# A change to a kernel

A Trainium2 kernel in Tile. Each change is traced through the code before it is run; then its result is given, and at the end why.

## The inputs

From the reference program:

~~~python
D_MODEL = 1024
BATCH = 1
SEQ = 256
DEPTH = 1
N_META = 16
BLOCK = 128
PAD_FRONT = BLOCK - N_META
HEAD_DIM = 64
FOX_HEADS = 8
SWA_Q_HEADS = 8
SWA_KV_HEADS = 2
WINDOW = 128
N_BUCKETS = 32
MAX_DISTANCE = 128
D_FF = 2816
EPS = 1e-6
NEG = -1e30
FORGET_BIAS_INIT = 2.0
FOX_W = FOX_HEADS * HEAD_DIM
SWA_QW = SWA_Q_HEADS * HEAD_DIM
SWA_KVW = SWA_KV_HEADS * HEAD_DIM
D_IN = 3 * FOX_W + FOX_HEADS + SWA_QW + 2 * SWA_KVW + 2 * D_MODEL
DEPTH_2 = 2
N_MIXERS = 2
N_A = (DEPTH_2 + 1) // 2
N_B = DEPTH_2 // 2
CHUNK = 128
A_WIDTH = D_MODEL
A_GROUPS = 8
A_GROUP_DIM = A_WIDTH // A_GROUPS
N_HEADS = 8
HEAD_DIM_2 = D_MODEL // N_HEADS // 2
V_HEAD_DIM = 2 * HEAD_DIM_2
QK_WIDTH = N_HEADS * 2 * HEAD_DIM_2
V_WIDTH = N_HEADS * V_HEAD_DIM
Q_BLOCK = 128
ROT_DIM = HEAD_DIM_2 // 4
ROPE_THETA = 500000.0
D_FF_2 = 4 * D_MODEL
PLE_DIM = 256
MAX_POS_OFFSET = 4096
RMS_EPS = 1e-6
LN_EPS = 1e-5
SUBLN_EPS = 1e-5
_drawn_inputs = setup_inputs
def setup_inputs(seed=0):
    out = dict(first_inputs(seed))
    for name, value in second_inputs(seed + 1).items():
        if name != "x":
            out[name + "_2"] = value
    return out
def setup_inputs(seed=0):
    import zlib
    import numpy as np
    out = dict(_drawn_inputs(seed))
    spreads = {}
    factors = {'forget_bias': 28.88,
     'fox_q_norm': 3.124,
     'fox_k_norm': 3.106,
     'swa_q_norm': 5.824,
     'swa_k_norm': 6.53,
     'swa_sinks': 8.0,
     'g_ple_pre_2': 4.957,
     'a_ln_g_2': 3.549,
     'a_ln_b_2': 7.77,
     'b_lam_q1_2': 8.0,
     'b_lam_k1_2': 4.471,
     'b_lam_q2_2': 8.0,
     'b_subln_g_2': 2.701,
     'ple_b_gate_2': 25.636}
    for name, (base, spread) in spreads.items():
        noise = np.random.default_rng([zlib.crc32(name.encode()), seed]).standard_normal(out[name].shape)
        drawn = base * np.exp(spread * noise) if base else spread * noise
        out[name] = __import__('jax').numpy.asarray(drawn.astype(out[name].dtype))
    for name, factor in factors.items():
        out[name] = (out[name] * factor).astype(out[name].dtype)
    return out
~~~

## The kernel

This version passes the check below. Parts that the changes do not touch are left out, as marked.

~~~python
import math
from collections import deque
from contextlib import ExitStack
import numpy as np
import concourse.bass as bass
import concourse.tile as tile
from concourse import mybir
from concourse._compat import with_exitstack
F32 = mybir.dt.float32
F32R = mybir.dt.float32r
I32 = mybir.dt.int32
ACT = mybir.ActivationFunctionType
ALU = mybir.AluOpType
PSUM = bass.MemoryType.PSUM
D = 1024
KD = 8
T = 272
M0 = 16
S = 256
# ... lines 20 to 25 stand in the diff
OH0 = 271
OH1 = 383
OHL = OH0 + OH1
TOK3 = [(0, 128), (128, 128), (256, 16)]
TOK2 = [(0, 128), (128, 128)]
PC = {}
def _pcols():
    n = 0
    for name in ["ffn1_norm", "mix_norm", "ffn2_norm"]:
        PC[name] = n
        n += 8
    for name in ["g_mix_pre", "g_mix_post", "g_ffn_pre", "g_ffn_post", "g_ple_pre", "g_ple_post", "ple_b_gate"]:
        for i in range(2):
            PC[name, i] = n
            n += 8
    for name in ["fox_q_norm", "fox_k_norm", "swa_q_norm", "swa_k_norm", "forget_bias", "subln_g"]:
        PC[name] = n
        n += 1
    for name, w in [("swa_sinks", 8), ("lam_q", 2), ("lam_k", 2), ("w_fa", 64)]:
        PC[name] = n
        n += w
    PC["end"] = n
_pcols()
CC = {"ident": 0, "ones": 128, "bones": 256, "mask": 258, "tril": 530, "invf": 658, "sgn": 659, "end": 660}
def _constants():
    c = np.zeros((128, CC["end"]), np.float32)
# ... lines 52 to 81 left out
def kernel_body(ctx, tc, hT_in, w_in_all, par_in, cst_in, oh_in, tab_in, pT_in, pos_in,
                           ln_in, wsT_in, out, plan, upto=99):
    nc = tc.nc
    PEe, V, A, G = nc.tensor, nc.vector, nc.scalar, nc.gpsimd
    perm = ctx.enter_context(tc.tile_pool(name="perm", bufs=1))
# ... lines 87 to 107 left out
    def prep_hi(u, n=1, dst=None):
        if u < n_units:
            h = dst if dst is not None else whl_p.tile([128, 1024], F32R, name="wh", tag="wh", bufs=LOOK + 3)
            for c in parts(n):
                A.activation(out=h[:, c], in_=stage[u][:, c], func=ACT.Copy)
            whi[u] = h
    def prep_lo(u, n=1, dst=None):
        if u < n_units:
            l = dst if dst is not None else whl_p.tile([128, 1024], F32R, name="wl", tag="wl", bufs=LOOK + 2)
# ... lines 117 to 133 left out
    side = []
    def start(gen):
        s = [0, gen, False]
        side.append(s)
        return s
    def step(s):
        try:
            s[0] = next(s[1])
            if s[0] is None:
                s[0] = 1
        except StopIteration:
            s[2] = True
            side.remove(s)
    def pump():
        for s in list(side):
# ... lines 149 to 151 left out
    def drain(s=None):
        if s is None:
            while side:
                for x in list(side):
                    if not x[2]:
                        step(x)
        else:
            while not s[2]:
                step(s)
# ... lines 161 to 177 left out
    def gemm(name, groups, K, rhs, ncol, evac, spare=0, extra=(), keep=1):
        held, out, nb = [], [], 0
        extra = dict(extra)
        def take(g, ps):
            stages = [evac(m, ps[i][:, 0:ncol]) or [] for i, m in enumerate(g)]
            for j in range(max(len(x) for x in stages) - keep):
                for x in stages:
                    if j < len(x) - keep:
                        x[j]()
            for f in held:
                f()
            held[:] = [x[j] for j in range(-keep, 0) for x in stages if x]
            if len(g) > 1:
                while held:
                    held.pop(0)()
        late = spare > 0
        for n, g in enumerate(groups):
            ps = []
            for i in range(len(g)):
                if i >= 4 or (len(g) == 1 and spare):
                    spare -= len(g) == 1
                    ps.append(aux("o"))
                else:
                    ps.append(mmps())
            for k in range(K):
                xh, xl = rhs(k)
                for i, m in enumerate(g):
                    if extra.get(nb) == "calm":
                        st["look"] = 1
                    elif nb in extra:
                        ahead(extra[nb])
                    nb += 1
                    wh, wl = block(name, k, m)
                    mm3(ps[i][:, 0:ncol], wh, wl, xh, xl, k == 0, k == K - 1)
            out.append((g, ps))
            if n or not late:
                for o in out:
                    take(*o)
                out = []
        for f in held:
            f()
# ... lines 219 to 235 left out
    load(0, FIRST)
    nc.sync.dma_start(out=hT[:, 1:4], in_=hv[:, 1:4])
    load(1)
    nc.sync.dma_start(out=hT[:, 4:6], in_=hv[:, 4:6])
    load(2)
    nc.sync.dma_start(out=hT[:, 6:8], in_=hv[:, 6:8])
    for u in range(3, NST):
        load(u)
    nc.sync.dma_start(out=cst, in_=cst_in)
    ident = C("ident", 128)
    ones = C("ones", 128)
    nhalf = perm.tile([128, 32], F32, name="nhalf")
    G.memset(nhalf, -0.5)
    scrap = perm.tile([128, 1], F32, name="scrap")
    def split_x(src, gcol, hi, lo):
        A.activation(out=hi, in_=src, func=ACT.Copy, scale=gcol)
        V.scalar_tensor_tensor(out=lo, in0=src, scalar=gcol, in1=hi.bitcast(F32), op0=ALU.mult, op1=ALU.subtract)
    def split_hi(src, hi):
        A.activation(out=hi, in_=src, func=ACT.Copy)
    def split_lo(src, hi, lo):
        V.tensor_tensor(out=lo, in0=src, in1=hi.bitcast(F32), op=ALU.subtract)
    def split(src, hi, lo):
        split_hi(src, hi)
        split_lo(src, hi, lo)
    def split_xh(src, gcol, hi):
        A.activation(out=hi, in_=src, func=ACT.Copy, scale=gcol)
    def split_xl(src, gcol, hi, lo):
        V.scalar_tensor_tensor(out=lo, in0=src, scalar=gcol, in1=hi.bitcast(F32), op0=ALU.mult, op1=ALU.subtract)
    def touch(func):
        A.activation(out=scrap, in_=nhalf[:, 0:1], func=func)
    class Sq:
        def __init__(self, ncol, sep=1):
            self.n, self.ncol, self.s, self.sep = 0, ncol, [], sep
        def square(self, src, s=None):
            s = s if s is not None else tt([128, self.ncol], "acc" if self.n == 0 else "sq", bufs=2 if self.n == 0 else 4)
            A.activation(out=s, in_=src, func=ACT.Square)
            if self.n == 0:
                self.acc = s
            self.s.append(s)
            self.n += 1
        def accum(self, i):
            if 0 < i < KD - self.sep:
                V.tensor_tensor(out=self.acc, in0=self.acc, in1=self.s[i], op=ALU.add)
        def later(self):
            for i in range(1, KD - self.sep):
                self.accum(i)
                yield 2
        def add(self, src):
            self.square(src)
            self.accum(self.n - 1)
    res = {}
    def norm_gen(sq, ncol, eps, waits, copy=True):
        toks = TOK3 if ncol == T else TOK2
        if waits[0]:
            yield waits[0]
        sa, sb = aux("t"), aux("s")
        one = sq.sep == 0
        st = [sa[:, 0:1], sa[:, 1:2] if one else sb[:, 0:1], sb[:, 1:2]]
        def stat(b, src, first, last):
# ... lines 295 to 297 left out
        for x in parts[:-1]:
            stat(0, x, x is parts[0], False)
            stat(1, x, x is parts[0], False)
        if waits[1]:
            yield waits[1]
# ... lines 303 to 305 left out
        if ncol == T:
            for x in parts:
                stat(2, x, x is parts[0], x is parts[-1])
# ... lines 309 to 311 left out
        G.tensor_tensor(out=r[:, 0:2], in0=r[:, 0:2], in1=nhalf[:, 0:2], op=ALU.pow)
        if ncol == T:
            G.tensor_tensor(out=r[0:16, 2:3], in0=r[0:16, 2:3], in1=nhalf[0:16, 0:1], op=ALU.pow)
        res["r"] = r
        if waits[2]:
            yield waits[2]
# ... lines 318 to 321 left out
        if copy:
            R = tt([128, T], "R")
            A.activation(out=R[:, 0:ncol], in_=rp[:, 0:ncol], func=ACT.Copy)
# ... lines 325 to 328 left out
    def xr(c0, ncol):
        h, l = xt["h"], xt["l"]
        return lambda k: (h[:, k, c0:c0 + ncol], l[:, k, c0:c0 + ncol])
    def resid(c0, gnext, sq):
        def f(m, ps):
            h = hT[:, m, c0:]
            hi, lo, g = xt["h"][:, m, c0:], xt["l"][:, m, c0:], P(gnext, m)
# ... lines 336 to 344 left out
    def finish(c0=M0):
        for k in range(KD):
            nc.sync.dma_start(out=out[k * 128:(k + 1) * 128, :], in_=hT[:, k, c0:c0 + S])
    sch = ctx.enter_context(tc.manual_schedule())
    touch(ACT.Silu)
# ... lines 350 to 372 left out
    def first_squares():
        for k in range(KD - SQ0, KD):
            square_x(k)
            yield 1
    start(first_squares())
    def swiglu(tag, ncol, sq, gnext, after):
# ... lines 379 to 384 left out
        def evac(m, ps):
            drain(rg)
# ... lines 387 to 389 left out
            if m < FF:
                pend[m] = t
                return [lambda: A.activation(out=t, in_=t, func=ACT.Silu), lambda: None]
# ... lines 393 to 397 left out
        touch(ACT.Silu)
        gemm(tag + "_w_in", [[0, FF, 1, FF + 1]] + [[m] for j in range(2, FF) for m in (j, FF + j)],
             KD, xr(c0, ncol), ncol, evac, 2)
# ... lines 401 to 403 left out
        gemm(tag + "_w_out", [[m] for m in range(KD)], FF,
             lambda k: (ah[k // per][:, k % per], al[k // per][:, k % per]), ncol, resid(c0, gnext, sq2))
# ... lines 406 to 408 left out
    def bias_vectors():
# ... lines 410 to 416 left out
        yield 24
        e = big.tile([8, OHL], F32, name="eb", tag="ep")
        for c0, n in ((0, OH0), (OH0, OH1)):
            ps = aux("t")
            PEe.matmul(ps[0:8, 0:n], lhsT=tab, rhs=oh[:, c0:c0 + n], start=True, stop=True)
            A.activation(out=e[:, c0:c0 + n], in_=ps[0:8, 0:n], func=ACT.Copy)
            yield 3
# ... lines 424 to 427 left out
        yield 3
        le = tt([128, 2], "le", bufs=1)
        A.activation(out=le, in_=ps[:, 0:2], func=ACT.Exp)
        yield 8
# ... lines 432 to 438 left out
    if upto == 1:
        return finish()
# ... lines 441 to 451 left out
    def mixer(sq, gnext):
        rg = start(norm_gen(sq, T, EPS, WAITS['mix']))
        x = xr(0, T)
        xs = xr(M0, S)
        s0 = big.tile([128, 1744], F32, name="s0", tag="slot0")
        kn = s0[:, 0:1088].rearrange("p (k t) -> p k t", k=4)
        kbn = s0[:, 1088:1360]
        vbn = s0[:, 1360:1744].rearrange("p (k t) -> p k t", k=3)
        qn = slot(1, [128, 4, T], F32, "qn")
        vn = slot(2, [128, 3, 512], F32, "vn")
        gate = [slot(3, [128, 8, S], F32, "ga"), slot(4, [128, 8, S], F32, "gb")]
        of = slot(5, [128, 2, 4, S], F32R, "of")
        osw = slot(6, [128, 2, 4, S], F32R, "osw")
        sb = [slot(7, [128, 4, 416], F32, "sb"), big.tile([128, 4, 416], F32, name="sbf", tag="f")]
        qbn = big.tile([128, 4, T], F32, name="qbn", tag="ep")
        hnk = big.tile([16, 4, T], F32R, name="hnk", tag="pT")
        nck = hnk[0:8, 2:4]
        def evac_R(ps, out):
            V.tensor_tensor(out=out, in0=ps, in1=res["R"][:, T - ps.shape[1]:], op=ALU.mult)
        class HeadNorm:
            def __init__(self):
                self.dst, self.g, self.sp = [], [], None
            def add(self, ps, dst, gcol):
                drain(rg)
                evac_R(ps, dst)
                s = ta([128, T], "hsq")
                A.activation(out=s, in_=dst, func=ACT.Square)
                self.dst.append(dst)
# ... lines 480 to 486 stand in the diff
                    o = self.rows * b + 2 * i
                    PEe.matmul(self.sp[0:n, o:o + 2], lhsT=s[:, c0:c0 + n], rhs=C("bones", 2), start=True, stop=True)
            def gen(self):
                r = self.rows
                m = tt([128, 48], "hm", bufs=1)
                for n, o, c in ((128, 0, 2 * r), (16, 2 * r, r)):
# ... lines 493 to 499 stand in the diff
                hh = hnk[:, 0:2]
                split(ph[0:r, 0:T], hh[0:r, 0], hh[0:r, 1])
                yield 4
                for i, (dst, g) in enumerate(zip(self.dst, self.g)):
                    pb = aux("o")
                    e = sel[0:r, 128 * i:128 * i + 128]
                    PEe.matmul(pb[:, 0:T], lhsT=e, rhs=hh[0:r, 0], start=True, stop=False)
# ... lines 507 to 512 stand in the diff
        gemm("wk", [[0, 1, 2, 3]], KD, x, T, lambda m, ps: pend.append(hn.add(ps, kn[:, m], P("fox_k_norm"))))
        gemm("wq", [[m] for m in range(4)], KD, x, T, lambda m, ps: pend.append(hn.add(ps, qn[:, m], gq[:, 0:1])))
        for j in range(2):
            d, o = sb[j], ebr.offset + 4 * j * OHL
            for dst, off, step, n in ((d[:, :, 0:144], 127, 8 * OHL - 1, 144), (d[:, :, 144:160], 0, 8 * OHL, 16),
                                      (d[:, :, 160:416], OH0 + 127, 8 * OHL - 1, 256)):
                nc.sync.dma_start(out=dst, in_=bass.AP(ebr.tensor, o + off, [[step, 128], [OHL, 4], [1, n]]))
        pf = mmps()
        for k in range(KD):
            xh, xl = x(k)
            mm3(pf[0:8, 0:T], wfa[:, 0, 8 * k:8 * k + 8], wfa[:, 1, 8 * k:8 * k + 8], xh, xl, k == 0, k == KD - 1)
        for g in pend:
            drain(g)
        hg = start(hn.gen())
        def forget():
            z = ta([8, T], "fz")
            V.tensor_tensor(out=z, in0=pf[0:8, 0:T], in1=res["R"][0:8, :], op=ALU.mult)
# ... lines 530 to 547 stand in the diff
        pend = []
        gemm("wqb", [[m] for m in range(4)], KD, x, T, lambda m, ps: pend.append(hn2.add(ps, qbn[:, m], gq[:, 1:2])))
        gemm("wkb", [[0]], KD, x, T, lambda m, ps: pend.append(hn2.add(ps, kbn, P("swa_k_norm"))))
        def v_gen(raw, dst, c0):
            yield 3
            pv = aux("t")
            for b, (t0, n) in enumerate(TOK3):
                PEe.transpose(pv[0:n, 128 * b:128 * b + 128], raw[:, t0:t0 + n], ident)
            A.activation(out=dst[:, 0:2, c0:c0 + 128], in_=pv[:, 0:256].rearrange("p (b c) -> p b c", b=2), func=ACT.Copy)
            A.activation(out=dst[0:16, 2, c0:c0 + 128], in_=pv[0:16, 256:384], func=ACT.Copy)
        def evac_v(dst):
            def f(m, ps):
                raw = big.tile([128, T], F32, name="raw", tag="sin" if m % 2 else "cos")
                evac_R(ps, raw)
                start(v_gen(raw, dst, 128 * m))
            return f
        gemm("wvb", [[0]], KD, x, T, evac_v(vbn))
        for g in pend:
            drain(g)
# ... lines 567 to 573 stand in the diff
            heads.append((h, r, qn[r, h // 2], kn[r, h // 2], vn[:, :, 64 * h:64 * h + 64], None, of, h // 2, h % 2))
        for t in range(4):
            for j in range(2):
                r = slice(64 * j, 64 * j + 64)
                heads.append((t + 4 * j, r, qbn[r, t], kbn[r, :], vbn[:, :, 64 * j:64 * j + 64],
                              sb[j][:, t], osw, t, j))
        hs = {}
        def at_a(i):
            h, r, q, k, v, bias, o, t, j = heads[i]
            if bias is None:
                pb = mmps()
                e8 = idr[0:8, h:h + 1].to_broadcast([8, 128])
                PEe.matmul(pb[:, 0:T], lhsT=e8, rhs=nck[:, 0], start=True, stop=False)
                PEe.matmul(pb[:, 0:T], lhsT=e8, rhs=nck[:, 1], start=False, stop=True)
                fb = ta([128, 416], "fb")
                V.tensor_tensor(out=fb[:, 0:144], in0=pb[:, 0:144], in1=C("mask", 272)[:, 128:272], op=ALU.add)
                V.tensor_tensor(out=fb[:, 144:416], in0=pb[:, 0:272], in1=C("mask", 272), op=ALU.add)
            else:
                fb = bias
            sc = aux("s")
            PEe.matmul(sc[:, 0:144], lhsT=q[:, 16:144], rhs=k[:, 0:144], start=True, stop=True)
            PEe.matmul(sc[:, 144:416], lhsT=q[:, 144:272], rhs=k, start=True, stop=True)
            n = ta([128, 418], "ns")
            p = ta([128, 418], "pr")
            mx = tt([128, 8], "mx")
            w = 0 if bias is None else 1
# ... lines 600 to 602 left out
            for b, (o0, s0_, l) in enumerate(((0, 0, 144), (145, 144, 272))):
                V.tensor_tensor_reduce(out=n[:, o0:o0 + l], in0=sc[:, s0_:s0_ + l], in1=fb[:, s0_:s0_ + l], scale=-1.0,
                                       scalar=nsink[:, h:h + 1] if w else 3e38, op0=ALU.add, op1=ALU.min,
                                       accum_out=mx[:, b:b + 1])
                A.activation(out=p[:, o0:o0 + l + w], in_=n[:, o0:o0 + l + w], func=ACT.Exp, scale=-1.0,
                             bias=mx[:, b:b + 1], accum_out=mx[:, 2 + b:3 + b])
            hs[i] = (p, mx)
        def at_b(i):
            p, mx = hs[i]
# ... lines 612 to 615 left out
            hs[i] = p
        def at_c(i):
            j = heads[i][8]
            p = hs[i]
            if j == 0:
                hs["o"] = aux("o")
            po = hs["o"]
            pt = aux("t")
            PEe.transpose(pt[:, 0:128], p[:, 0:128], ident)
            PEe.transpose(pt[:, 128:256], p[:, 145:273], ident)
            PEe.transpose(pt[:, 256:384], p[:, 273:401], ident)
            PEe.transpose(po[0:16, 256:384], p[:, 128:144], ident)
            PEe.transpose(po[0:16, 384:512], p[:, 401:417], ident)
            t = big.tile([128, 384], F32, name="pt", tag="pt" if i % 2 else "praw")
            tc_ = tt([16, 256], "ptc")
            A.activation(out=t, in_=pt[:, 0:384], func=ACT.Copy)
            A.activation(out=tc_, in_=po[0:16, 256:512], func=ACT.Copy)
            hs[i] = (t, tc_, po)
        def at_e(i):
            h, r, q, k, v, bias, o, t, j = heads[i]
            pt, pc, po = hs.pop(i)
            o0, o1 = po[r, 0:128], po[r, 128:256]
            PEe.matmul(o0, lhsT=v[:, 0], rhs=pt[:, 0:128], start=True, stop=False)
            PEe.matmul(o0, lhsT=v[0:16, 1], rhs=pc[:, 0:128], start=False, stop=True)
            PEe.matmul(o1, lhsT=v[:, 0], rhs=pt[:, 128:256], start=True, stop=False)
            PEe.matmul(o1, lhsT=v[:, 1], rhs=pt[:, 256:384], start=False, stop=False)
            PEe.matmul(o1, lhsT=v[0:16, 2], rhs=pc[:, 128:256], start=False, stop=True)
# ... lines 643 to 661 stand in the diff
                t = tt([128, T], "t")[:, 0:S]
                evac_R(ps, t)
                A.activation(out=gate[g][:, m], in_=t, func=ACT.Tanh, scale=0.5)
            return f
        gemm("wga", [[m] for m in range(KD)], KD, xs, S, evac_gate(0))
        gemm("wgb", [[m] for m in range(KD)], KD, xs, S, evac_gate(1))
        yh = slot(0, [128, KD, S], F32R, "yh")
        yl = slot(1, [128, KD, S], F32R, "yl")
        yf = slot(2, [128, KD, S], F32, "yf")
        def evac_f(m, ps):
            V.scalar_tensor_tensor(out=yf[:, m], in0=gate[0][:, m], scalar=1.0, in1=ps, op0=ALU.add, op1=ALU.mult)
        def evac_s(m, ps):
            t = ta([128, T], "t")[:, 0:S]
            V.scalar_tensor_tensor(out=t, in0=gate[1][:, m], scalar=1.0, in1=ps, op0=ALU.add, op1=ALU.mult)
            V.tensor_tensor(out=t, in0=t, in1=yf[:, m], op=ALU.add)
            return [lambda: split_hi(t, yh[:, m]), lambda: split_lo(t, yh[:, m], yl[:, m])]
        singles = [[m] for m in range(KD)]
        gemm("wbf", singles, 4, lambda k: (of[:, 0, k], of[:, 1, k]), S, evac_f)
        drain()
        gemm("wbs", singles, 4, lambda k: (osw[:, 0, k], osw[:, 1, k]), S, evac_s)
        new_x()
        sq2 = Sq(S, 0)
        gemm("w_out", [[0, 1, 2, 3], [4], [5], [6], [7]], KD, lambda k: (yh[:, k], yl[:, k]), S, resid(M0, gnext, sq2))
        return sq2
    sq = mixer(sq, "ffn2_norm")
    if upto == 2:
        return finish()
    late = {}
    def late_loads():
        w = big.tile([128, 2, KD, 128], F32, name="wsb", tag="slot3")
# ... lines 692 to 701 left out
    if upto == 3:
        return finish()
    FIRST4 = [[0, 1, 2, 3]] + [[m] for m in range(4, KD)]
    hs_ = hT[:, :, M0:]
    class Post:
# ... lines 707 to 710 left out
        def evac(self, m, ps):
            self.sq.add(ps)
            A.activation(out=self.f[:, m], in_=ps, func=ACT.Copy, scale=P(self.g, m))
        def finish(self, gnext, filler=None, catch=()):
            rg = start(norm_gen(self.sq, S, EPS, (1, 2, 3) if filler else (0, 0, 0), False))
            if filler:
                filler()
            drain(rg)
            R = res["Rp"][:, 0:S]
            if not gnext:
                for m in range(0, KD, 2):
                    t = slot(m // 2, [128, 2, S], F32, "t2")
                    h = hs_[:, m:m + 2]
                    for j in range(m, m + 2):
                        A.activation(out=self.f[:, j], in_=self.f[:, j], func=ACT.Copy, scale=P(self.g, j))
                    V.tensor_tensor(out=t, in0=self.f[:, m:m + 2], in1=R.unsqueeze(1).to_broadcast([128, 2, S]), op=ALU.mult)
                    V.tensor_tensor(out=h, in0=h, in1=t, op=ALU.add)
                    nc.sync.dma_start(out=out[m * 128:(m + 2) * 128, :].rearrange("(a p) t -> p a t", p=128), in_=h)
                return None
            new_x()
            sq2 = Sq(S, 0)
            st["look"] = LOOK
            for m in range(KD + 1):
                if m in catch:
                    ahead()
                if m < KD:
                    t = tt([128, T], "t")[:, 0:S]
                    h = hs_[:, m]
                    if self.raw:
                        V.scalar_tensor_tensor(out=t, in0=self.f[:, m], scalar=P(self.g, m), in1=R, op0=ALU.mult, op1=ALU.mult)
                    else:
                        V.tensor_tensor(out=t, in0=self.f[:, m], in1=R, op=ALU.mult)
                    V.tensor_tensor(out=h, in0=h, in1=t, op=ALU.add)
                    A.activation(out=xt["h"][:, m, M0:], in_=h, func=ACT.Copy, scale=P(gnext, m))
                    sq2.square(h, self.f[:, m])
                if m:
                    i = m - 1
                    V.scalar_tensor_tensor(out=xt["l"][:, i, M0:], in0=hs_[:, i], scalar=P(gnext, i),
                                           in1=xt["h"][:, i, M0:].bitcast(F32), op0=ALU.mult, op1=ALU.subtract)
            start(sq2.later())
            return sq2
    def proj_tokens(name, m0, evac, rg):
        h, l = xt["h"], xt["l"]
        ps = {(f, b): mmps() for f in range(2) for b in range(2)}
        for k in range(KD):
            for f in range(2):
                wh, wl = block(name, k, m0 + 4 * f, 4)
                for b in range(2):
                    c = slice(M0 + 128 * b, M0 + 128 * b + 128)
# ... lines 760 to 762 left out
                    PEe.matmul(o, lhsT=xl, rhs=wh, start=False, stop=k == KD - 1)
        drain(rg)
        for b in range(2):
            for f in range(2):
                evac(b, f, ps[f, b])
    pl = {}
    def ple_load(i):
        raw = big.tile([128, 2, S], F32, name="praw", tag="praw")
        G.dma_start(out=raw, in_=pT_in[:, i * 2 * S:(i + 1) * 2 * S].rearrange("p (k t) -> p k t", k=2))
        pl["p"] = big.tile([128, 2, 2, S], F32R, name="pT", tag="pT")
        split(raw, pl["p"][:, 0], pl["p"][:, 1])
        pl["e"] = big.tile([128, KD, S], F32, name="ep", tag="ep")
    def ple_proj(i, ms):
        def evac(m, ps):
            A.activation(out=pl["e"][:, m], in_=ps, func=ACT.Copy)
        gemm(("proj", i), [[m] for m in ms], 2, lambda k: (pl["p"][:, 0, k], pl["p"][:, 1, k]), S, evac)
    def ple(i, sq, gnext):
        rg = start(norm_gen(sq, S, EPS, WAITS['ple']))
        po = Post(("g_ple_post", i), True)
        def evac(m, ps):
            drain(rg)
            t = ta([128, T], "t")[:, 0:S]
            V.tensor_tensor(out=t, in0=ps, in1=res["R"][:, 0:S], op=ALU.mult)
            def product():
                V.tensor_tensor(out=po.f[:, m], in0=t, in1=pl["e"][:, m], op=ALU.mult)
                po.sq.square(po.f[:, m])
# ... lines 789 to 796 stand in the diff
        al = [slot(4 + j, [128, 8, S], F32R, "rl") for j in range(4)]
        def evac(m, ps):
            drain(rg)
            t = ta([128, T], "t")[:, 0:S]
            V.scalar_tensor_tensor(out=t, in0=ps, scalar=0.0, in1=res["R"][:, 0:S], op0=ALU.max, op1=ALU.mult)
            hi, lo = ah[m // 8][:, m % 8], al[m // 8][:, m % 8]
            return [lambda: A.activation(out=t, in_=t, func=ACT.Square), lambda: split_hi(t, hi),
                    lambda: split_lo(t, hi, lo)]
        gemm(("up", i), [[0, 1, 2, 3, 4]] + [[m] for m in range(5, FF2)], KD, xr(M0, S), S, evac, 1)
# ... lines 806 to 812 stand in the diff
        touch(ACT.Gelu_apprx_tanh)
        v = slot(1, [128, 2, D], F32, "gv")
        u = slot(0, [128, KD, S], F32, "gu")
        yh = slot(2, [128, KD, S], F32R, "gyh")
        yl = slot(4, [128, KD, S], F32R, "gyl")
        ws, bs, ln = late["ws"], late["bs"], late["ln"]
        def evac_v(b, f, ps):
            A.activation(out=v[:, b, 512 * f:512 * f + 512], in_=ps, func=ACT.Gelu_apprx_tanh, scale=res["r"][:, b:b + 1])
        proj_tokens("a_w_in", 8, evac_v, rg)
        def layernorm():
            yield 2
            for b in range(2):
                st6 = tt([128, 2, 6], "bst")
                for f in range(2):
                    V.bn_stats(out=st6[:, f], in_=v[:, b, 512 * f:512 * f + 512])
                mv = tt([128, 4], "mv")
                V.bn_aggr(out=mv[:, 0:2], in_=st6)
                V.tensor_scalar(out=mv[:, 2:3], in0=mv[:, 1:2], scalar1=1e-5, scalar2=None, op0=ALU.add)
                G.tensor_tensor(out=mv[:, 2:3], in0=mv[:, 2:3], in1=nhalf[:, 0:1], op=ALU.pow)
                yield 3
                V.tensor_scalar(out=v[:, b], in0=v[:, b], scalar1=mv[:, 0:1], scalar2=mv[:, 2:3], op0=ALU.subtract, op1=ALU.mult)
                yield 3
                V.tensor_tensor(out=v[:, b], in0=v[:, b], in1=ln[:, 0], op=ALU.mult)
                yield 3
                V.tensor_tensor(out=v[:, b], in0=v[:, b], in1=ln[:, 1], op=ALU.add)
                yield 3
        lg = start(layernorm())
        def spatial(g, ps):
            for b in range(2):
                PEe.matmul(ps[:, 128 * b:128 * b + 128], lhsT=v[:, b, 128 * g:128 * g + 128], rhs=ws[:, g], start=True, stop=True)
            t = ta([128, T], "s")[:, 0:S]
            def mix():
                V.tensor_tensor(out=t.rearrange("p (b c) -> p b c", b=2), in0=ps[:, 0:S].rearrange("p (b c) -> p b c", b=2),
                                in1=bs[:, g].unsqueeze(1).to_broadcast([128, 2, 128]), op=ALU.add)
                V.tensor_tensor(out=t, in0=t, in1=u[:, g], op=ALU.mult)
                split_hi(t, yh[:, g])
            return [mix, lambda: split_lo(t, yh[:, g], yl[:, g])]
        def evac_u(m, ps):
            t = tt([128, T], "t")[:, 0:S]
            V.tensor_tensor(out=t, in0=ps, in1=res["R"][:, 0:S], op=ALU.mult)
            A.activation(out=u[:, m], in_=t, func=ACT.Gelu_apprx_tanh)
            if m >= 4:
                drain(lg)
                return spatial(m - 4, aux("o"))
        gemm("a_w_in", [[m] for m in range(KD)], KD, xr(M0, S), S, evac_u, 2)
        rest = [spatial(g, aux(t)) for g, t in ((4, "o"), (5, "o"), (6, "s"), (7, "t"))]
        for i in range(5):
            if i < 4:
                rest[i][0]()
            if i:
# ... lines 863 to 869 stand in the diff
        return finish()
    def rotary_tables():
        pi = late["pos"]
        a, n, t = ta([128, S], "ra"), ta([128, S], "rn"), ta([128, S], "rt")
        yield 6
        V.tensor_copy(out=a, in_=pi)
        cos = big.tile([128, S], F32, name="cos", tag="cos")
        sin = big.tile([128, S], F32, name="sin", tag="sin")
        V.tensor_scalar(out=a, in0=a, scalar1=C("invf", 1), scalar2=None, op0=ALU.mult)
        V.tensor_scalar(out=n, in0=a, scalar1=1.0 / (2 * math.pi), scalar2=12582912.0, op0=ALU.mult, op1=ALU.add)
        V.tensor_scalar(out=n, in0=n, scalar1=12582912.0, scalar2=None, op0=ALU.subtract)
        yield 6
        c1 = 6.28125
        c2 = float(np.float32(round((2 * math.pi - c1) * 2 ** 20) / 2 ** 20))
        c3 = 2 * math.pi - c1 - c2
        for cc in (c1, c2, c3):
            V.scalar_tensor_tensor(out=a, in0=n, scalar=-cc, in1=a, op0=ALU.mult, op1=ALU.add)
        V.tensor_scalar(out=a, in0=a, scalar1=3.1415925, scalar2=-3.1415925, op0=ALU.min, op1=ALU.max)
        yield 6
        A.activation(out=sin, in_=a, func=ACT.Sin)
        A.activation(out=t, in_=a, func=ACT.Sin, scale=0.5)
        yield 6
        V.tensor_tensor(out=t, in0=t, in1=t, op=ALU.mult)
        V.tensor_scalar(out=cos, in0=t, scalar1=-2.0, scalar2=1.0, op0=ALU.mult, op1=ALU.add)
        V.tensor_scalar(out=sin, in0=sin, scalar1=C("sgn", 1), scalar2=None, op0=ALU.mult)
        rot["c"], rot["s"] = cos, sin
    sq = sqrelu(0, sq, lambda: start(rotary_tables()))
    if upto == 5:
        return finish()
    sq = ple(0, sq, ("g_mix_pre", 1))
    if upto == 6:
        return finish()
    def diff(sq):
# ... lines 903 to 906 left out
        def evac_v(b, f, ps):
            A.activation(out=v[:, b, 512 * f:512 * f + 512], in_=ps, func=ACT.Copy, scale=res["r"][:, b:b + 1])
        def table():
            yield 7
            touch(ACT.Exp)
        start(table())
        proj_tokens("qkv", 16, evac_v, rg)
        R = res["R"][:, 0:S]
        rc, rs = rot["c"], rot["s"]
        V.tensor_tensor(out=rc, in0=rc, in1=R, op=ALU.mult)
        V.tensor_tensor(out=rs, in0=rs, in1=R, op=ALU.mult)
        swap = list(range(8, 16)) + list(range(8)) + list(range(16, 32))
        def dt(i, shape, name):
            return big.tile(shape, F32, name=name, tag=f"slot{i}")
        work = [dt(3 + j, [128, 2048], "dw") for j in range(2)]
        qk = {}
        def two(a):
            return a.unsqueeze(1).to_broadcast([128, 2, S])
        def evac_qk(h, ps):
            ps = ps.rearrange("p (a b) -> p a b", a=2)
            d = work[h % 2][:, 0:512].rearrange("p (a b) -> p a b", a=2)
            t = slot(5 + h % 2, [128, 2, S], F32, "sw")
            V.stream_shuffle(out=t, in_=ps, mask=swap)
            V.tensor_tensor(out=t, in0=t, in1=two(rs), op=ALU.mult)
            V.tensor_tensor(out=d, in0=ps, in1=two(rc), op=ALU.mult)
            V.tensor_tensor(out=d, in0=d, in1=t, op=ALU.add)
            qk[h, 0], qk[h, 1] = d[:, 0], d[:, 1]
# ... lines 934 to 940 stand in the diff
            for c in range(2):
                r = slice(64 * c, 64 * c + 64)
                PEe.matmul(sc[c][:, 0:128], lhsT=q[r, 0:128], rhs=k[r, 0:128], start=True, stop=True)
                PEe.matmul(sc[c][:, 128:384], lhsT=q[r, 128:256], rhs=k[r, :], start=True, stop=True)
            for c in range(2):
                n = w[:, 512 + 384 * c:896 + 384 * c]
                p = w[:, 1280 + 384 * c:1664 + 384 * c]
                for b, (c0, l, mk) in enumerate(((0, 128, C("mask", 272)[:, 144:272]), (128, 256, C("mask", 272)[:, 16:272]))):
                    i = 2 * b + c
                    V.tensor_tensor_reduce(out=n[:, c0:c0 + l], in0=sc[c][:, c0:c0 + l], in1=mk, scale=-0.125, scalar=3e38,
                                           op0=ALU.add, op1=ALU.min, accum_out=mx[:, i:i + 1])
# ... lines 952 to 974 stand in the diff
            PEe.matmul(po[:, 128:256], lhsT=at[:, 128:256], rhs=vh(0), start=True, stop=False)
            PEe.matmul(po[:, 128:256], lhsT=at[:, 256:384], rhs=vh(1), start=False, stop=True)
            o = ta([128, T], "s")[:, 0:S]
            for b in range(2):
                A.activation(out=o[:, 128 * b:128 * b + 128], in_=po[:, 128 * b:128 * b + 128], func=ACT.Square,
                             accum_out=mx[:, 12 + b:13 + b])
            V.tensor_scalar(out=mx[:, 12:14], in0=mx[:, 12:14], scalar1=1.0 / 128, scalar2=1e-5, op0=ALU.mult, op1=ALU.add)
            G.tensor_tensor(out=mx[:, 12:14], in0=mx[:, 12:14], in1=nhalf[:, 0:2], op=ALU.pow)
# ... lines 983 to 993 stand in the diff
            ps = aux("o") if h == 0 else mmps()
            for j in range(2):
                for k in range(KD):
                    wh, wl = block("qkv", k, h + 8 * j)
                    mm3(ps[:, S * j:S * j + S], wh, wl, *xq(k), k == 0, k == KD - 1)
            evac_qk(h, ps)
            last = start(head(h))
        po = Post(("g_mix_post", 1))
        ple_load(1)
        def heads(k):
# ... lines 1004 to 1010 stand in the diff
    if upto == 7:
        return finish()
    sq = sqrelu(1, sq, lambda: None)
    if upto == 8:
        return finish()
    ple(1, sq, None)
def _pack(inputs, plan, n_units):
    w = {}
    f = lambda n: np.asarray(inputs[n])
    w["ffn1_w_in"], w["ffn1_w_out"] = f("ffn1_w_in")[0], f("ffn1_w_out")[0]
    w["ffn2_w_in"], w["ffn2_w_out"] = f("ffn2_w_in")[0], f("ffn2_w_out")[0]
    wi = f("w_in")[0]
    order = [h for t in range(4) for h in (t, t + 4)]
    w["wq"], w["wk"], w["wv"], wfa = wi[:, 0:512], wi[:, 512:1024], wi[:, 1024:1536], wi[:, 1536:1544]
    w["wqb"] = wi[:, 1544:2056].reshape(D, 8, 64)[:, order].reshape(D, 512)
    w["wkb"], w["wvb"] = wi[:, 2056:2184], wi[:, 2184:2312]
    w["wga"], w["wgb"] = wi[:, 2312:3336], wi[:, 3336:4360]
    w["wbf"] = f("w_branch_fox")[0]
    w["wbs"] = f("w_branch_swa")[0].reshape(8, 64, D)[order].reshape(512, D)
    w["w_out"] = f("w_out")[0]
    w["a_w_in"], w["a_w_out"] = f("a_w_in_2")[0], f("a_w_out_2")[0]
    w["qkv"], w["w_o"] = f("b_w_qkv_2")[0], f("b_w_o_2")[0]
    for i in range(2):
        w["up", i], w["down", i] = f("f_w_up_2")[i], f("f_w_down_2")[i]
        w["proj", i], w["pgate", i] = f("ple_w_proj_2")[i], f("ple_w_gate_2")[i]
# ... lines 1036 to 1085 left out
~~~

## The check

Each version is built for the chip and then run in the instruction-level simulator with its race detector on. The run must end, and the outputs must be finite and agree with the reference within bounds. A version can fail by a data race, a semaphore race, a deadlock, NaN or inf, wrong values, a read of memory that it has not written, or a refusal by the build. The simulator fills memory that was never written with NaN and refuses most reads of bytes that still belong to an earlier tile. Tile gives a tile its slot at its first write; tiles of one tag take their slots in the order in which the code first writes them, while other ready work may be reordered; a deadlock over slots is found when the kernel is built.

## Change 1, to the kernel above

~~~diff
--- before.py
+++ after.py
@@ -20,6 +20,10 @@
 FF = 22
 FF2 = 32
 NEG = -1e30
+TUNE = {'hn': {16: 28, 10: 18}, 'hs': 3, 'at': (4, 2, 3, 3), 'tb': (20,), 'fg': (2, 2, 2, 2),
+        'head': (5, 4, 3, 4, 3, 5, 3), 'head0': 9,
+        'x_wo': {40: 'slot6', 48: 'slot3', 56: 'slot7'}, 'x_ao': {40: 'slot6', 48: 'slot3', 56: 'slot7'},
+        'x_dn': {233: 'slot0', 237: 'slot4', 241: 'slot1'}, 'x_pg': {48: 'calm'}, 'catch': (2, 4, 6)}
 WAITS = {'ffn1': (31, 1, 5), 'ffn2': (32, 1, 5), 'mix': (24, 2, 5), 'gmlp': (6, 1, 2), 'diff': (13, 1, 2), 'ple': (37, 1, 4), 'up': (40, 1, 5)}
 EPS = 1e-6
 LAMBDA_INIT = 0.8 - 0.6 * math.exp(-0.3 * 1)
@@ -480,7 +484,7 @@
                 self.g.append(gcol)
                 return start(self.stat(len(self.dst) - 1, s))
             def stat(self, i, s):
-                yield 3 + 2 * (i % 4)
+                yield TUNE['hs'] + 2 * (i % 4)
                 if self.sp is None:
                     self.sp = aux("s")
                 for b, (c0, n) in enumerate(TOK3):
@@ -493,7 +497,7 @@
                     V.tensor_scalar(out=m[0:n, o:o + c], in0=self.sp[0:n, o:o + c], scalar1=1.0 / 64, scalar2=EPS,
                                     op0=ALU.mult, op1=ALU.add)
                     G.tensor_tensor(out=m[0:n, o:o + c], in0=m[0:n, o:o + c], in1=nhalf[0:n, 0:c], op=ALU.pow)
-                yield 8 + 2 * r
+                yield TUNE['hn'][r]
                 ph = aux("t")
                 for b, (c0, n) in enumerate(TOK3):
                     PEe.transpose(ph[0:r, c0:c0 + n], m[0:n, r * b:r * b + r], ident[0:n, 0:n])
@@ -507,6 +511,10 @@
                     PEe.matmul(pb[:, 0:T], lhsT=e, rhs=hh[0:r, 1], start=False, stop=True)
                     V.scalar_tensor_tensor(out=dst, in0=dst, scalar=g, in1=pb[:, 0:T], op0=ALU.mult, op1=ALU.mult)
                     yield 2
+        def table():
+            yield TUNE['tb'][0]
+            touch(ACT.Ln)
+        start(table())
         hn = HeadNorm()
         hn.rows = 16
         pend = []
@@ -530,18 +538,20 @@
             V.tensor_scalar(out=z, in0=z, scalar1=P("forget_bias", 0, 1, 8), scalar2=None, op0=ALU.add)
             e = ta([8, T], "fe")
             V.scalar_tensor_tensor(out=e, in0=z, scalar=-1.0, in1=z, op0=ALU.mult, op1=ALU.min)
-            yield 2
+            yield TUNE['fg'][0]
             A.activation(out=e, in_=e, func=ACT.Exp)
-            yield 2
+            yield TUNE['fg'][1]
             V.tensor_scalar(out=e, in0=e, scalar1=1.0, scalar2=None, op0=ALU.add)
             A.activation(out=e, in_=e, func=ACT.Ln)
-            yield 2
+            yield TUNE['fg'][2]
             V.scalar_tensor_tensor(out=e, in0=z, scalar=0.0, in1=e, op0=ALU.min, op1=ALU.subtract)
             c = ta([8, T], "fc")
             V.tensor_tensor_scan(out=c, data0=ones[0:8, 0:1].to_broadcast([8, T]), data1=e, initial=0.0, op0=ALU.mult, op1=ALU.add)
-            yield 2
+            yield TUNE['fg'][3]
             V.tensor_scalar(out=c, in0=c, scalar1=-1.0, scalar2=None, op0=ALU.mult)
             split(c, nck[:, 0], nck[:, 1])
+            yield 4
+            touch(ACT.Tanh)
         start(forget())
         hn2 = HeadNorm()
         hn2.rows = 10
@@ -567,7 +577,9 @@
         drain(hg)
         hg2 = start(hn2.gen())
         gemm("wv", [[m] for m in range(4)], KD, x, T, evac_v(vn))
-        drain()
+        for s in list(side):
+            if s is not hg2:
+                drain(s)
         heads = []
         for h in range(8):
             r = slice(64 * (h % 2), 64 * (h % 2) + 64)
@@ -643,19 +655,22 @@
             if j:
                 split(po[:, 0:256], o[:, 0, t], o[:, 1, t])
         def attn_gen():
+            w = TUNE['at']
             at_a(0)
-            yield 4
+            yield w[0]
             at_b(0)
             for i in range(16):
+                if i == 7:
+                    drain(hg2)
                 if i < 15:
                     at_a(i + 1)
-                    yield 2
+                    yield w[1]
                 at_c(i)
-                yield 3
+                yield w[2]
                 if i < 15:
                     at_b(i + 1)
                 at_e(i)
-                yield 3
+                yield w[3]
         ag = start(attn_gen())
         def evac_gate(g):
             def f(m, ps):
@@ -789,8 +804,8 @@
             return [lambda: A.activation(out=t, in_=t, func=ACT.Sigmoid, bias=P(("ple_b_gate", i), m)), product,
                     lambda: po.sq.accum(m)]
         touch(ACT.Sigmoid)
-        gemm(("pgate", i), [[0, 1, 2, 3, 4], [5], [6], [7]], KD, xr(M0, S), S, evac, 1, {48: "calm"}, 2)
-        return po.finish(gnext, None, (2, 4, 6))
+        gemm(("pgate", i), [[0, 1, 2, 3, 4], [5], [6], [7]], KD, xr(M0, S), S, evac, 1, TUNE["x_pg"], 2)
+        return po.finish(gnext, None, TUNE["catch"])
     def sqrelu(i, sq, after):
         rg = start(norm_gen(sq, S, EPS, WAITS['up']))
         ah = [slot(j, [128, 8, S], F32R, "rh") for j in range(4)]
@@ -806,7 +821,7 @@
         after()
         po = Post(("g_ffn_post", i))
         gemm(("down", i), [[m] for m in range(KD)], FF2, lambda k: (ah[k // 8][:, k % 8], al[k // 8][:, k % 8]), S, po.evac, 0,
-             {233: "slot0", 237: "slot4", 241: "slot1"})
+             TUNE["x_dn"])
         return po.finish(("g_ple_pre", i), lambda: ple_proj(i, range(4, 8)))
     def gmlp(sq):
         rg = start(norm_gen(sq, S, EPS, WAITS['gmlp']))
@@ -863,7 +878,7 @@
                 rest[i - 1][1]()
         ple_load(0)
         po = Post(("g_mix_post", 0))
-        gemm("a_w_out", FIRST4, KD, lambda k: (yh[:, k], yl[:, k]), S, po.evac, 0, {40: "slot6", 48: "slot3", 56: "slot7"})
+        gemm("a_w_out", FIRST4, KD, lambda k: (yh[:, k], yl[:, k]), S, po.evac, 0, TUNE["x_ao"])
         return po.finish(("g_ffn_pre", 0), lambda: ple_proj(0, range(4)))
     sq = gmlp(sq)
     if upto == 4:
@@ -934,7 +949,7 @@
         def head(h):
             w = work[h % 2]
             q, k = qk[h, 0], qk[h, 1]
-            yield 5
+            yield TUNE['head'][0] if h else TUNE['head0']
             mx = tt([128, 16], "dmx")
             sc = [aux("s"), aux("t")]
             pr = []
@@ -952,23 +967,23 @@
                     A.activation(out=p[:, c0:c0 + l], in_=n[:, c0:c0 + l], func=ACT.Exp, scale=-1.0, bias=mx[:, i:i + 1],
                                  accum_out=mx[:, 4 + i:5 + i])
                 pr.append(p)
-            yield 4
+            yield TUNE['head'][1]
             V.reciprocal(out=mx[:, 8:12], in_=mx[:, 4:8])
             V.tensor_scalar(out=mx[:, 8:12].rearrange("p (b c) -> p b c", c=2)[:, :, 1], in0=mx[:, 8:12].rearrange("p (b c) -> p b c", c=2)[:, :, 1],
                             scalar1=rot["lam"], scalar2=None, op0=ALU.mult)
             for b, (c0, l) in enumerate(((0, 128), (128, 256))):
                 A.activation(out=pr[1][:, c0:c0 + l], in_=pr[1][:, c0:c0 + l], func=ACT.Copy, scale=mx[:, 9 + 2 * b:10 + 2 * b])
-            yield 3
+            yield TUNE['head'][2]
             for b, (c0, l) in enumerate(((0, 128), (128, 256))):
                 V.scalar_tensor_tensor(out=pr[0][:, c0:c0 + l], in0=pr[0][:, c0:c0 + l], scalar=mx[:, 8 + 2 * b:9 + 2 * b],
                                        in1=pr[1][:, c0:c0 + l], op0=ALU.mult, op1=ALU.subtract)
-            yield 4
+            yield TUNE['head'][3]
             pt = aux("o")
             for j in range(3):
                 PEe.transpose(pt[:, 128 * j:128 * j + 128], pr[0][:, 128 * j:128 * j + 128], ident)
             at = pr[1]
             A.activation(out=at, in_=pt[:, 0:384], func=ACT.Copy)
-            yield 3
+            yield TUNE['head'][4]
             po = aux("o")
             vh = lambda b: v[:, b, 128 * h:128 * h + 128]
             PEe.matmul(po[:, 0:128], lhsT=at[:, 0:128], rhs=vh(0), start=True, stop=True)
@@ -983,11 +998,11 @@
             for b in range(2):
                 A.activation(out=o[:, 128 * b:128 * b + 128], in_=po[:, 128 * b:128 * b + 128], func=ACT.Copy,
                              scale=mx[:, 12 + b:13 + b])
-            yield 5
+            yield TUNE['head'][5]
             for b in range(2):
                 PEe.transpose(po[:, 256 + 128 * b:384 + 128 * b], o[:, 128 * b:128 * b + 128], ident)
             split_xh(po[:, 256:512], rot["g"], oh_[:, h])
-            yield 3
+            yield TUNE['head'][6]
             split_xl(po[:, 256:512], rot["g"], oh_[:, h], ol_[:, h])
         xq = xr(M0, S)
         for h in range(KD):
@@ -1004,7 +1019,7 @@
             if k == KD - 1:
                 drain(last)
             return oh_[:, k], ol_[:, k]
-        gemm("w_o", FIRST4, KD, heads, S, po.evac, 0, {40: "slot6", 48: "slot3", 56: "slot7"})
+        gemm("w_o", FIRST4, KD, heads, S, po.evac, 0, TUNE["x_wo"])
         drain()
         return po.finish(("g_ffn_pre", 1), lambda: ple_proj(1, range(4)))
     sq = diff(sq)
~~~

### Trace

1. Hunks in order.
 - TUNE: a dictionary of yield counts and gemm `extra` maps.
 - `stat`: `yield TUNE['hs'] + 2 * (i % 4)`, still 3.
 - `HeadNorm.gen`: the yield after the pow goes from `8 + 2 * r` to `TUNE['hn'][r]`.
 - mixer: a new generator `table()`, yielding 20 and then running `touch(ACT.Ln)`. It touches `scrap` and `nhalf`.
 - `forget`: yields renamed, plus `yield 4` and `touch(ACT.Tanh)` at the end.
 - After wv: `drain()` becomes a drain of every generator except `hg2`.
 - `attn_gen`: renamed yields, and `drain(hg2)` at `i == 7`.
 - pgate, down, a_w_out, w_o: maps taken from TUNE.
 - `head`: renamed yields; head 0 starts with 9 in place of 5.

2. Names and constants. `'hn'` has keys 16 and 10. `hn.rows = 16` and `hn2.rows = 10`, so both lookups hit: 40 becomes 28, and 28 becomes 18. `'at'` is (4, 2, 3, 3), `'fg'` is four 2s, `'head'` is (5, 4, 3, 4, 3, 5, 3); each matches the constants it replaces. `x_wo`, `x_ao`, `x_dn`, `x_pg` and `catch` equal the removed literals. `gemm` runs `extra = dict(extra)`, so a shared map is not altered. TUNE is defined at module level before any use.

3. Shorter waits in `gen`. Could the transposes read `m` before the GpSimd pow has written it? The yield only places instructions in the text. `m` is a tile, written by V and G and then read by PE, and Tile puts the semaphores there. No value depends on the count.

4. `hg2` left running: which data can be early? `hg2` scales `qbn` (four entries) and `kbn`. The fox heads 0..7 in `heads` use `qn`, `kn`, `vn` and `nck`. The SWA heads are items 8..15 and use `qbn[r, t]` and `kbn[r, :]`. `at_a(i + 1)` first names item 8 at i = 7, and `drain(hg2)` stands just before it in that trip. So on the first trip (i = 0, `at_a(1)`) and a middle one (i = 4, `at_a(5)`) only fox data is used; at i = 7 the norm is complete in program order before the scores read it; the last trip has no `at_a`.

5. `hnk` sharing. `hg2` writes `hnk[:, 0:2]` through `hh`; the fox heads read `nck = hnk[0:8, 2:4]`. These are different columns. `nck` is written by `forget`, which is not `hg2`, so at the latest the loop drains it before `at_a(0)` is issued. `hn` also used `hh`, but `drain(hg)` precedes `start(hn2.gen())`.

6. Generator bookkeeping. The loop iterates `list(side)`, and `drain(s)` steps until `s[2]`, so a removal does not disturb it. In `attn_gen`, `drain(hg2)` is a no-op once `hg2[2]` is true. If `hg2` is still live, it stands before `ag` in `side` because it started earlier, so the same pass over the copy has already handled it; a second `side.remove` is not reached from there.

7. PSUM tag "o". Does `hg2`, taking `aux("o")` for `pb`, collide with `hs["o"]`, which is held from `at_c(j=0)` to `at_e(j=1)`? Taking one pump per block, wv gives 4 groups × 8 = 32 pumps. `hg2` starts at pump 1, wakes at 19, splits, wakes at 23, and then does its five entries at 23, 25, 27, 29 and 31. All five `pb` tiles would be issued inside wv, leaving only the ending step. The body of `pump` and its call site are left out, as is the buffer count of "o". Even if `pb` tiles came later, each is released by its own `scalar_tensor_tensor`, so one free slot next to `po` serves them in turn. The printed lines show no cycle.

8. Head 0 at 9. Pumps for head 0: 1, 10 (scores), 14, 17, 21 (transposes), 24 (attention output), 29, 32. Its last read of `work[0]` is `at` at pump 24. `evac_qk(2)`, which rewrites `work[0][:, 0:512]`, comes after 32 further blocks, and q and k were read at pump 10. Head 1 starts at 17, scores at 22 and takes `aux("o")` at 33, while head 0's `po` gets its last read at 32. Head 0's "s" and "t" banks are read in the same stage that fills them. The order holds, and tile dependencies cover the rest.

9. The touches. `touch` is `A.activation(out=scrap, in_=nhalf[:, 0:1], func=func)` with neither bias nor scale given. `nhalf` is filled by `G.memset(nhalf, -0.5)`, so the argument is initialised and equals -0.5. What does each function give there?
 - Silu, Sigmoid, Gelu_apprx_tanh, Exp and Tanh are finite at -0.5. The new `touch(ACT.Tanh)` gives about -0.46.
 - `touch(ACT.Ln)` is new among the printed touches. The Trainium skill's ScalarE page states that ACTIVATE computes `func(scale * in + bias)`. With scale 1 and bias 0 that is ln(-0.5), which is outside the real logarithm's domain. A simulator that evaluates the function gives NaN in all 128 partitions of `scrap`.

10. Is that touch reached? `start(table())` stands in the mixer without a condition. It yields 20 and then touches. The wk and wq gemms alone issue 4 × 8 × 2 = 64 blocks, and the later drain finishes any generator other than `hg2`. So it always runs. Does anything read `scrap`? No printed line does, so the NaN does not reach `out`. The fault then rests on whether NaN "on the way" counts: the check lists NaN or inf as a failure of its own, beside finite outputs. The real `Ln` in `forget` takes 1 + exp(min(z, -z)), between 1 and 2, and is safe. The Trainium skill does not give a special result for Ln of a negative number.

11. Hazards of `scrap`. All touches write it from ScalarE, it is a tile, so Tile orders these writes, and nothing reads it. No race arises.

12. Weighing. The reordering of `hg2` closes by `drain(hg2)` at `i == 7`, and the timing changes close by tile dependencies. A slot problem on "o" would need unseen lines. The one certain oddity is the logarithm of -0.5, written on every schedule while the mixer runs, before any attention. The forecast is a stop on a non-finite instruction result; the remaining chance is that a scratch value nobody reads is not examined.

Verdict before the run: it produces NaN or inf (chance of passing: 24 in 100).

### Result

The version produced NaN or inf.

~~~text
NonfiniteError: dt.float32@nhalf_94_set:[[32, 128], [1, 1]]_acted has 128 nan elements, 100%
~~~

## Trying a fix

Steps 9 and 10 found this: the new `touch(ACT.Ln)` in `table()` evaluates ln(-0.5). The pattern `[[32, 128], [1, 1]]` on `nhalf` is `nhalf[:, 0:1]`, and all 128 results are NaN. The repair is to give `Ln` a positive argument; `scale=-1.0` does so at this one call.

~~~diff
--- before.py
+++ after.py
@@ -514,5 +514,5 @@
         def table():
             yield TUNE['tb'][0]
-            touch(ACT.Ln)
+            A.activation(out=scrap, in_=nhalf[:, 0:1], func=ACT.Ln, scale=-1.0)
         start(table())
         hn = HeadNorm()
~~~

The argument becomes 0.5, so `Ln` writes about -0.69 to `scrap`. Tile, engine and place in the order stay the same, and the other printed touches are finite at -0.5. No memory is added. The remaining risk is a second fault hidden by the early stop, such as one from the shifted yields of `head`. The printed code shows no fault there, so a pass is likely. Chance of passing: 88 in 100.

The patched version passed the check.

The run confirms that a positive argument for `Ln` is enough for the check. It does not test any other hunk alone, and the patched version was not run on a chip. The patch cures the fault, because the non-finite value is no longer computed. It adds no order and gives up no part of the change. No other printed touch is undefined at -0.5, so no other printed place needs mending.

## Why change 1 failed

The rule that decides the result comes from the message: an activation's result must be finite, whether or not anything reads it. The passing kernel had the same `touch` body. What protected it was that the printed functions, such as Silu, Sigmoid, Gelu_apprx_tanh and Exp, are finite at the fill value.

On a chip, no printed line reads `scrap`, so the outputs should not change and only the checker objects (not run).

The trace in hindsight. Step 9 decided it: it set the fill value -0.5 against the logarithm's domain. Step 10 holds too: the touch always runs, and no printed line reads `scrap`. The pump counts in steps 7 and 8, and the order within a pass in step 6, rest on the body of `pump` and its call site, which are left out. The result settles the doubt in step 12: a scratch value that nothing reads is examined too. The patched version keeps `drain(hg2)` at `i == 7` and the new yields, so together they passed the simulator.

To carry over. When a change passes a new function to a shared dummy activation, evaluate that function at the dummy's actual input, since this checker rejects a NaN result even in a scratch tile that nothing reads.
